# Reordered opening phase of the first feed-forward block: load order, summed squares for the row norms, and modulation, normalisation and first weight group interleaved two feature blocks at a time

A Trainium2 kernel in Tile, reviewed for correctness before it was run.

## The reference

~~~python
import math
import jax
import jax.numpy as jnp
from jax import lax
import numpy as np
D_MODEL = 1024
BATCH = 1
SEQ = 256
DEPTH = 2
GRID_W = 64
CTX_LEN = 256
N_MOD = 9
RMS_EPS = 1e-6
GN_EPS = 1e-6
D_FF = 2816
NA_HEADS = 8
NA_HEAD_DIM = 64
NA_WIDTH = NA_HEADS * NA_HEAD_DIM
WIN_R = 8
WIN_C = 16
HY_WIDTH = D_MODEL - NA_WIDTH
HY_BANDS = 8
HY_EMB = 1 + 2 * HY_BANDS
HY_ORDER = 64
HY_TARGET = 1e-2
HY_FAST_PCT = 0.3
HY_SLOW_PCT = 1.5
EVEN_IN = 3 * NA_WIDTH + 3 * HY_WIDTH
EVEN_CAT = NA_WIDTH + HY_WIDTH
RET_HEADS = 4
RET_KEY_DIM = D_MODEL // RET_HEADS
RET_VAL_DIM = 2 * RET_KEY_DIM
RET_QK = RET_HEADS * RET_KEY_DIM
RET_V = RET_HEADS * RET_VAL_DIM
RET_IN = 2 * RET_QK + 2 * RET_V
RET_CHUNK = 128
ROPE_BASE = 10000.0
kernel_name = "hybrid_na_hyena_retention_dit"
def rms_norm(x, gain):
    xf = x.astype(jnp.float32)
    y = xf * lax.rsqrt(jnp.mean(xf * xf, axis=-1, keepdims=True) + RMS_EPS)
    return (y * gain).astype(x.dtype)
def modulate(x, gain, shift, scale):
    return rms_norm(x, gain) * (1 + scale) + shift
def swiglu(h, w_in, w_out):
    a, b = jnp.split(h @ w_in, 2, axis=-1)
    return (jax.nn.silu(a) * b) @ w_out
def split_heads(t, n_heads):
    b, l, _ = t.shape
    return t.reshape(b, l, n_heads, -1).transpose(0, 2, 1, 3)
def merge_heads(t):
    b, h, l, d = t.shape
    return t.transpose(0, 2, 1, 3).reshape(b, l, h * d)
def axial_rope_tables(length, head_dim):
    t = jnp.arange(length)
    n_freq = head_dim // 4
    inv = ROPE_BASE ** (-jnp.arange(n_freq, dtype=jnp.float32) / n_freq)
    ang_r = (t // GRID_W).astype(jnp.float32)[:, None] * inv
    ang_c = (t % GRID_W).astype(jnp.float32)[:, None] * inv
    ang = jnp.concatenate([ang_r, ang_c], axis=-1)
    return jnp.cos(ang), jnp.sin(ang)
def apply_axial_rope(x, cos, sin):
    nf = x.shape[-1] // 4
    xr1, xr2, xc1, xc2 = jnp.split(x.astype(jnp.float32), 4, axis=-1)
    cr, cc = cos[:, :nf], cos[:, nf:]
    sr, sc = sin[:, :nf], sin[:, nf:]
    out = jnp.concatenate([xr1 * cr - xr2 * sr, xr1 * sr + xr2 * cr,
                           xc1 * cc - xc2 * sc, xc1 * sc + xc2 * cc], axis=-1)
    return out.astype(x.dtype)
def qk_norm(t, gain):
    tf = t.astype(jnp.float32)
    return (tf * lax.rsqrt(jnp.mean(tf * tf, axis=-1, keepdims=True) + RMS_EPS) * gain).astype(t.dtype)
def dense_attention(q, k, v):
    s = jnp.einsum('bhqd,bhkd->bhqk', q, k).astype(jnp.float32) * (q.shape[-1] ** -0.5)
    p = jax.nn.softmax(s, axis=-1).astype(v.dtype)
    return jnp.einsum('bhqk,bhkd->bhqd', p, v)
def neighbourhood_attention(q, k, v, k_ctx, v_ctx, rpb):
    b, h, length, d = q.shape
    rows = length // GRID_W
    wr = min(WIN_R, rows)
    q = q.reshape(b, h, rows, GRID_W, d)
    k = k.reshape(b, h, rows, GRID_W, d)
    v = v.reshape(b, h, rows, GRID_W, d)
    col = jnp.arange(GRID_W)
    col_start = jnp.clip(col - WIN_C // 2, 0, GRID_W - WIN_C)
    col_idx = col_start[:, None] + jnp.arange(WIN_C)[None, :]
    dc_idx = col_idx - col[:, None] + (WIN_C - 1)
    scale = d ** -0.5
    n_win = wr * WIN_C
    def row_block(r):
        rs = jnp.clip(r - wr // 2, 0, rows - wr)
        dr_idx = rs + jnp.arange(wr) - r + (WIN_R - 1)
        bias = rpb[:, dr_idx[None, :, None], dc_idx[:, None, :]].astype(jnp.float32)
        q_r = lax.dynamic_index_in_dim(q, r, axis=2, keepdims=False)
        k_w = jnp.take(lax.dynamic_slice_in_dim(k, rs, wr, axis=2), col_idx, axis=3)
        v_w = jnp.take(lax.dynamic_slice_in_dim(v, rs, wr, axis=2), col_idx, axis=3)
        s_win = jnp.einsum('bhqd,bhrqjd->bhqrj', q_r, k_w).astype(jnp.float32) * scale + bias
        s_ctx = jnp.einsum('bhqd,bhcd->bhqc', q_r, k_ctx).astype(jnp.float32) * scale
        s = jnp.concatenate([s_win.reshape(b, h, GRID_W, n_win), s_ctx], axis=-1)
        p = jax.nn.softmax(s, axis=-1).astype(v.dtype)
        p_win = p[..., :n_win].reshape(b, h, GRID_W, wr, WIN_C)
        return (jnp.einsum('bhqrj,bhrqjd->bhqd', p_win, v_w)
                + jnp.einsum('bhqc,bhcd->bhqd', p[..., n_win:], v_ctx))
    out = lax.map(row_block, jnp.arange(rows))
    return out.transpose(1, 2, 0, 3, 4).reshape(b, h, length, d)
def short_conv(u, w, b):
    up = jnp.pad(u, ((0, 0), (1, 1), (0, 0)))
    return up[:, :-2] * w[0] + up[:, 1:-1] * w[1] + up[:, 2:] * w[2] + b
def hyena_filter(length, fw1, fb1, fw2, fb2, fw3, fb3, fw4, freq):
    t = jnp.linspace(0.0, 1.0, length, dtype=jnp.float32)[:, None]
    w = 2.0 * math.pi * jnp.arange(length, dtype=jnp.float32)[:, None] / length
    bands = jnp.linspace(1e-4, HY_BANDS - 1, HY_BANDS, dtype=jnp.float32)
    emb = jnp.concatenate([t, jnp.cos(bands * w), -jnp.sin(bands * w)], axis=-1)
    h = jnp.sin(freq * (emb @ fw1 + fb1))
    h = jnp.sin(freq * (h @ fw2 + fb2))
    h = jnp.sin(freq * (h @ fw3 + fb3))
    h = (h @ fw4).astype(jnp.float32)
    max_decay = math.log(HY_TARGET) / HY_FAST_PCT
    min_decay = math.log(HY_TARGET) / HY_SLOW_PCT
    deltas = jnp.linspace(min_decay, max_decay, HY_WIDTH, dtype=jnp.float32)
    window = jnp.exp(-t * jnp.abs(deltas))
    h_fwd = h[:, :HY_WIDTH] * window
    h_bwd = h[:, HY_WIDTH:] * window
    return jnp.concatenate([h_fwd[:1] + h_bwd[:1], h_fwd[1:],
                            jnp.zeros((1, HY_WIDTH), jnp.float32), h_bwd[1:][::-1]], axis=0)
def long_conv(u, filt):
    length = u.shape[1]
    uf = jnp.fft.rfft(u.astype(jnp.float32), n=2 * length, axis=1)
    kf = jnp.fft.rfft(filt, n=2 * length, axis=0)
    return jnp.fft.irfft(uf * kf[None], n=2 * length, axis=1)[:, :length]
def hyena_operator(u, conv_w, conv_b, filter_params, d_bias):
    uc = short_conv(u, conv_w, conv_b)
    x0, x1, v = jnp.split(uc, 3, axis=-1)
    z = v * x1
    filt = hyena_filter(u.shape[1], *filter_params)
    y = long_conv(z, filt).astype(z.dtype) + z * d_bias
    return y * x0
def na_hyena_mixer(h_lat, h_ctx, w_in, w_out, q_gain, k_gain, rpb, conv_w, conv_b,
                   filter_params, d_bias, ctx_out):
    p_lat = h_lat @ w_in
    p_ctx = h_ctx @ w_in
    qa_l, ka_l, va_l = [split_heads(t, NA_HEADS) for t in jnp.split(p_lat[..., :3 * NA_WIDTH], 3, axis=-1)]
    qa_c, ka_c, va_c = [split_heads(t, NA_HEADS) for t in jnp.split(p_ctx[..., :3 * NA_WIDTH], 3, axis=-1)]
    k_c = qk_norm(ka_c, k_gain)
    a_lat = merge_heads(neighbourhood_attention(qk_norm(qa_l, q_gain), qk_norm(ka_l, k_gain), va_l,
                                                k_c, va_c, rpb))
    b_lat = hyena_operator(p_lat[..., 3 * NA_WIDTH:], conv_w, conv_b, filter_params, d_bias)
    o_lat = jnp.concatenate([a_lat, b_lat], axis=-1) @ w_out
    if not ctx_out:
        return o_lat, None
    a_ctx = merge_heads(dense_attention(qk_norm(qa_c, q_gain), k_c, va_c))
    b_ctx = hyena_operator(p_ctx[..., 3 * NA_WIDTH:], conv_w, conv_b, filter_params, d_bias)
    o_ctx = jnp.concatenate([a_ctx, b_ctx], axis=-1) @ w_out
    return o_lat, o_ctx
def retention_scan(q, k, v, log_gamma, state0):
    b, h, length, dk = q.shape
    dv = v.shape[-1]
    n = length // RET_CHUNK
    def chunks(a):
        return a.astype(jnp.float32).reshape(b, h, n, RET_CHUNK, a.shape[-1]).transpose(2, 0, 1, 3, 4)
    j = jnp.arange(RET_CHUNK, dtype=jnp.float32)
    diff = j[:, None] - j[None, :]
    lg = log_gamma.astype(jnp.float32)
    dmask = jnp.where(diff[None] >= 0, jnp.exp(lg[:, None, None] * jnp.maximum(diff, 0.0)[None]), 0.0)
    xi = jnp.exp(lg[:, None] * (j + 1.0))
    zeta = jnp.exp(lg[:, None] * (RET_CHUNK - 1.0 - j))
    g_chunk = jnp.exp(lg * RET_CHUNK)
    def step(state, inp):
        qc, kc, vc = inp
        inner = jnp.einsum('bhid,bhjd->bhij', qc, kc) * dmask
        o = (jnp.einsum('bhij,bhje->bhie', inner, vc)
             + jnp.einsum('bhid,bhde->bhie', qc, state) * xi[..., None])
        state = state * g_chunk[:, None, None] + jnp.einsum('bhjd,bhje->bhde', kc * zeta[..., None], vc)
        return state, o
    state, o = lax.scan(step, state0, (chunks(q), chunks(k), chunks(v)))
    return o.transpose(1, 2, 0, 3, 4).reshape(b, h, length, dv), state
def retention_mixer(h_lat, h_ctx, w_in, w_out, logit_f, logit_b, rope_cos, rope_sin, ctx_out):
    def project(hh):
        q, k, v, g = jnp.split(hh @ w_in, [RET_QK, 2 * RET_QK, 2 * RET_QK + RET_V], axis=-1)
        return (split_heads(q, RET_HEADS), split_heads(k, RET_HEADS) * (RET_KEY_DIM ** -0.5),
                split_heads(v, RET_HEADS), g)
    def output(y, g, dtype):
        mu = jnp.mean(y, axis=-1, keepdims=True)
        var = jnp.mean(jnp.square(y - mu), axis=-1, keepdims=True)
        y = merge_heads((y - mu) * lax.rsqrt(var + GN_EPS)).astype(dtype)
        return (jax.nn.silu(g) * y) @ w_out
    q_l, k_l, v_l, g_l = project(h_lat)
    q_l = apply_axial_rope(q_l, rope_cos, rope_sin)
    k_l = apply_axial_rope(k_l, rope_cos, rope_sin)
    q_c, k_c, v_c, g_c = project(h_ctx)
    lg_f = jax.nn.log_sigmoid(logit_f.astype(jnp.float32))
    lg_b = jax.nn.log_sigmoid(logit_b.astype(jnp.float32))
    zero = jnp.zeros((h_lat.shape[0], RET_HEADS, RET_KEY_DIM, RET_VAL_DIM), jnp.float32)
    flip = lambda a: jnp.flip(a, axis=2)
    o_cf, s_f = retention_scan(q_c, k_c, v_c, lg_f, zero)
    o_cb, s_b = retention_scan(flip(q_c), flip(k_c), flip(v_c), lg_b, zero)
    o_lf, _ = retention_scan(q_l, k_l, v_l, lg_f, s_f)
    o_lb, _ = retention_scan(flip(q_l), flip(k_l), flip(v_l), lg_b, s_b)
    o_lat = output(o_lf + flip(o_lb), g_l, h_lat.dtype)
    if not ctx_out:
        return o_lat, None
    o_ctx = output(o_cf + flip(o_cb), g_c, h_ctx.dtype)
    return o_lat, o_ctx
def setup_inputs(seed: int = 0) -> dict:
    key = jax.random.key(seed)
    ks = iter(jax.random.split(key, 40))
    def nrm(shape, scale):
        return scale * jax.random.normal(next(ks), shape, jnp.float32)
    d = D_MODEL
    n_even = (DEPTH + 1) // 2
    n_odd = DEPTH // 2
    gamma = 1.0 - 2.0 ** (-5.0 - np.arange(RET_HEADS))
    logit0 = jnp.asarray(np.log(gamma / (1.0 - gamma)), jnp.float32)
    return {
        "x": nrm((BATCH, SEQ, d), 1.0),
        "c": nrm((BATCH, d), 1.0),
        "ctx": nrm((BATCH, CTX_LEN, d), 1.0),
        "c_ctx": nrm((d,), 1.0),
        "w_mod": nrm((DEPTH, d, N_MOD * d), 0.5 * d ** -0.5),
        "b_mod": nrm((DEPTH, N_MOD * d), 0.02),
        "norm_gain": 1.0 + nrm((DEPTH, 3, d), 0.05),
        "ffn_a_in": nrm((DEPTH, d, 2 * D_FF), d ** -0.5),
        "ffn_a_out": nrm((DEPTH, D_FF, d), D_FF ** -0.5),
        "ffn_b_in": nrm((DEPTH, d, 2 * D_FF), d ** -0.5),
        "ffn_b_out": nrm((DEPTH, D_FF, d), D_FF ** -0.5),
        "even_in": nrm((n_even, d, EVEN_IN), d ** -0.5),
        "even_out": nrm((n_even, EVEN_CAT, d), EVEN_CAT ** -0.5),
        "na_q_gain": 1.0 + nrm((n_even, NA_HEAD_DIM), 0.05),
        "na_k_gain": 1.0 + nrm((n_even, NA_HEAD_DIM), 0.05),
        "na_rpb": nrm((n_even, NA_HEADS, 2 * WIN_R - 1, 2 * WIN_C - 1), 0.1),
        "hy_conv_w": nrm((n_even, 3, 3 * HY_WIDTH), 3 ** -0.5),
        "hy_conv_b": nrm((n_even, 3 * HY_WIDTH), 0.02),
        "hy_fw1": nrm((n_even, HY_EMB, HY_ORDER), HY_EMB ** -0.5),
        "hy_fb1": nrm((n_even, HY_ORDER), 0.1),
        "hy_fw2": nrm((n_even, HY_ORDER, HY_ORDER), HY_ORDER ** -0.5),
        "hy_fb2": nrm((n_even, HY_ORDER), 0.1),
        "hy_fw3": nrm((n_even, HY_ORDER, HY_ORDER), HY_ORDER ** -0.5),
        "hy_fb3": nrm((n_even, HY_ORDER), 0.1),
        "hy_fw4": nrm((n_even, HY_ORDER, 2 * HY_WIDTH), 0.05 * HY_ORDER ** -0.5),
        "hy_freq": 1.0 + nrm((n_even, HY_ORDER), 0.1),
        "hy_bias": nrm((n_even, HY_WIDTH), 0.5),
        "ret_in": nrm((n_odd, d, RET_IN), d ** -0.5),
        "ret_out": nrm((n_odd, RET_V, d), RET_V ** -0.5),
        "ret_logit_f": logit0 + nrm((n_odd, RET_HEADS), 0.1),
        "ret_logit_b": logit0 + nrm((n_odd, RET_HEADS), 0.1),
    }
def reference(x, c, ctx, c_ctx, w_mod, b_mod, norm_gain, ffn_a_in, ffn_a_out, ffn_b_in, ffn_b_out,
              even_in, even_out, na_q_gain, na_k_gain, na_rpb, hy_conv_w, hy_conv_b,
              hy_fw1, hy_fb1, hy_fw2, hy_fb2, hy_fw3, hy_fb3, hy_fw4, hy_freq, hy_bias,
              ret_in, ret_out, ret_logit_f, ret_logit_b):
    b = x.shape[0]
    rope_cos, rope_sin = axial_rope_tables(x.shape[1], RET_KEY_DIM)
    x_lat, x_ctx = x, ctx
    for i in range(DEPTH):
        last = i == DEPTH - 1
        mod_l = (jax.nn.silu(c) @ w_mod[i] + b_mod[i]).reshape(b, N_MOD, 1, D_MODEL)
        mod_c = (jax.nn.silu(c_ctx) @ w_mod[i] + b_mod[i]).reshape(N_MOD, 1, D_MODEL)
        x_lat = x_lat + 0.5 * mod_l[:, 2] * swiglu(modulate(x_lat, norm_gain[i, 0], mod_l[:, 0], mod_l[:, 1]),
                                                 ffn_a_in[i], ffn_a_out[i])
        x_ctx = x_ctx + 0.5 * mod_c[2] * swiglu(modulate(x_ctx, norm_gain[i, 0], mod_c[0], mod_c[1]),
                                              ffn_a_in[i], ffn_a_out[i])
        h_l = modulate(x_lat, norm_gain[i, 1], mod_l[:, 3], mod_l[:, 4])
        h_c = modulate(x_ctx, norm_gain[i, 1], mod_c[3], mod_c[4])
        if i % 2 == 0:
            e = i // 2
            filter_params = (hy_fw1[e], hy_fb1[e], hy_fw2[e], hy_fb2[e], hy_fw3[e], hy_fb3[e], hy_fw4[e], hy_freq[e])
            o_l, o_c = na_hyena_mixer(h_l, h_c, even_in[e], even_out[e], na_q_gain[e], na_k_gain[e], na_rpb[e],
                                      hy_conv_w[e], hy_conv_b[e], filter_params, hy_bias[e], not last)
        else:
            o = i // 2
            o_l, o_c = retention_mixer(h_l, h_c, ret_in[o], ret_out[o], ret_logit_f[o], ret_logit_b[o],
                                       rope_cos, rope_sin, not last)
        x_lat = x_lat + mod_l[:, 5] * o_l
        x_lat = x_lat + 0.5 * mod_l[:, 8] * swiglu(modulate(x_lat, norm_gain[i, 2], mod_l[:, 6], mod_l[:, 7]),
                                                 ffn_b_in[i], ffn_b_out[i])
        if not last:
            x_ctx = x_ctx + mod_c[5] * o_c
            x_ctx = x_ctx + 0.5 * mod_c[8] * swiglu(modulate(x_ctx, norm_gain[i, 2], mod_c[6], mod_c[7]),
                                                  ffn_b_in[i], ffn_b_out[i])
    return x_lat
_drawn_inputs = setup_inputs
def setup_inputs(seed=0):
    import zlib
    import numpy as np
    out = dict(_drawn_inputs(seed))
    spreads = {}
    factors = {'na_q_gain': 8.0,
     'na_k_gain': 8.0,
     'na_rpb': 41.912,
     'hy_conv_b': 8.0,
     'hy_fb1': 8.0,
     'hy_fb2': 8.0,
     'hy_fb3': 7.114,
     'hy_freq': 8.0}
    for name, (base, spread) in spreads.items():
        noise = np.random.default_rng([zlib.crc32(name.encode()), seed]).standard_normal(out[name].shape)
        drawn = base * np.exp(spread * noise) if base else spread * noise
        out[name] = jnp.asarray(drawn.astype(out[name].dtype))
    for name, factor in factors.items():
        out[name] = (out[name] * factor).astype(out[name].dtype)
    return out
~~~

## The kernel before

This version passed the check below.

Parts that the change does not touch are left out, as marked.

~~~python
import math
from contextlib import ExitStack
import numpy as np
import concourse.bass as bass
import concourse.tile as tile
from concourse import mybir
F32 = mybir.dt.float32
F32R = mybir.dt.float32r
BF16 = mybir.dt.bfloat16
AF = mybir.ActivationFunctionType
ALU = mybir.AluOpType
AX = mybir.AxisListType
P = 128
D = 1024
KB = D // P
L = 256
TOK = 2 * L
DFF = 2816
NJ = DFF // P
NH = NJ // 2
EPS = 1e-6
MAGIC = 12582912.0
TWO_PI = float(np.nextafter(np.float32(2 * math.pi), np.float32(0)))
LOG_SET = "natural_log_exp_and_others"
WSLOT = NH * P
C_GAIN = 0
C_BMOD = C_GAIN + 48
C_C2 = C_BMOD + 144
C_CONV = C_C2 + 16
C_QKG = C_CONV + 48
# ... lines 31 to 33 left out
C_FB = C_FW3 + 64
C_EMB = C_FB + 4
C_LOGIT = C_EMB + 256
C_ID = C_LOGIT + 8
C_ONE = C_ID + P
C_BLK = C_ONE + P
C_SEL = C_BLK + P
C_N = C_SEL + 2
def _mod_tiles():
    return [(l, i, b) for l, i in [(0, j) for j in range(2, 9)] + [(1, j) for j in range(9)] for b in range(KB)]
def body(ctx, tc, I, out):
    nc = tc.nc
    V, S, T, SY, G = nc.vector, nc.scalar, nc.tensor, nc.sync, nc.gpsimd
    wraw = ctx.enter_context(tc.tile_pool(name="wraw", bufs=4))
    whl = ctx.enter_context(tc.tile_pool(name="whl", bufs=4))
    modp = ctx.enter_context(tc.tile_pool(name="modp", bufs=2))
    one = ctx.enter_context(tc.tile_pool(name="one", bufs=1))
    pagep = ctx.enter_context(tc.tile_pool(name="pagep", bufs=1))
    sml = ctx.enter_context(tc.tile_pool(name="sml", bufs=6))
    psp = ctx.enter_context(tc.tile_pool(name="psp", bufs=7, space=bass.MemoryType.PSUM))
    pso = ctx.enter_context(tc.tile_pool(name="pso", bufs=1, space=bass.MemoryType.PSUM))
    ctx.enter_context(tc.manual_schedule())
    NPAGE = 58
# ... lines 57 to 59 left out
    def page(shape=None, dt=F32, name="page"):
        tag = free.pop(0)
        low[0] = min(low[0], len(free))
        t = pagep.tile(shape or [P, TOK], dt, tag=tag, name=name)
        held[id(t)] = (tag, t)
        return t
    def drop(*ts):
        for t in ts:
            free.append(held.pop(id(t))[0])
    def ps(shape=None, name="ps"):
        return psp.tile(shape or [P, 512], F32, tag="ps", name=name)
# ... lines 71 to 74 left out
    cst = one.tile([P, C_N], F32, name="cst")
# ... lines 76 to 78 left out
    epst = one.tile([P, 1], F32, name="epst")
    scb = one.tile([P, 2, D], F32, name="scb")
    junk = one.tile([P, D], BF16, name="junk")
    MOD = [one.tile([P, 9, KB, 2], F32, name=f"mod{l}") for l in range(2)]
    gst = [one.tile([P, KB, 2], F32, name=f"gs{i}") for i in range(2)]
    gate = one.tile([P, KB, 2], F32, name="gate")
# ... lines 85 to 105 left out
    def w_dma():
# ... lines 107 to 110 left out
        t = wraw.tile([P, WSLOT], F32, tag="raw", name="raw")
# ... lines 112 to 114 left out
    def w_split():
# ... lines 116 to 122 left out
        hi = whl.tile([P, WSLOT], F32R, tag="hi", name="whi")
        lo = whl.tile([P, WSLOT], F32R, tag="lo", name="wlo")
# ... lines 125 to 130 left out
    def w_halves():
# ... lines 132 to 136 left out
        hi = whl.tile([P, WSLOT], F32R, tag="hi", name="whi")
        lo = whl.tile([P, WSLOT], F32R, tag="lo", name="wlo")
# ... lines 139 to 150 left out
    def w_paged():
# ... lines 152 to 154 left out
        while wpos["dma"] <= i:
            w_dma()
        t = raws.pop(i)
        w = [[page(dt=F32R, name="wphi") for _ in range(2)], [page(dt=F32R, name="wplo") for _ in range(2)]]
        for j in range(2):
            split_to(t[:, j * 512:(j + 1) * 512], w[0][j], w[1][j])
        w_dma()
        return w
    def w_drop(w):
        if isinstance(w, list):
            drop(*w[0], *w[1])
    def mm3k(o, w, k, x, x0, x1):
        if isinstance(w, list):
            mm3(o, (w[0][k // 4], w[1][k // 4]), k % 4 * P, (k % 4 + 1) * P, x, x0, x1, k == 0, k == KB - 1)
        else:
            mm3(o, w, k * P, (k + 1) * P, x, x0, x1, k == 0, k == KB - 1)
    def mm3(o, w, c0, c1, x, x0, x1, start, stop):
        T.matmul(o, lhsT=w[0][:, c0:c1], rhs=x[0][:, x0:x1], start=start, stop=False)
        T.matmul(o, lhsT=w[0][:, c0:c1], rhs=x[1][:, x0:x1], start=False, stop=False)
        T.matmul(o, lhsT=w[1][:, c0:c1], rhs=x[0][:, x0:x1], start=False, stop=stop)
    mlist = _mod_tiles()
    mpos = {"dma": 0, "get": 0}
    mtile = {}
    def m_dma():
# ... lines 179 to 181 left out
        t = modp.tile([P, D], F32, tag="wm", name="wm")
# ... lines 183 to 185 left out
    def mod_step(n=1):
        for _ in range(n):
# ... lines 188 to 194 left out
            bcol = cst[:, C_BMOD + l * 72 + idx * 8 + b:C_BMOD + l * 72 + idx * 8 + b + 1]
            for s in range(1 if (l == 1 and idx >= 5) else 2):
                V.tensor_tensor_reduce(out=junk, in0=t, in1=scb[:, s, :], scale=1.0, scalar=bcol,
                                       op0=ALU.mult, op1=ALU.add,
# ... lines 199 to 201 left out
    def mod_need(l, idx):
        while mpos["get"] < len(mlist) and mlist[mpos["get"]][:2] <= (l, idx):
            mod_step()
    def gcol(l, n):
        return cst[:, C_GAIN + (l * 3 + n) * 8:C_GAIN + (l * 3 + n) * 8 + 8]
    X = [[None] * 4, [None] * 4]
# ... lines 208 to 211 left out
    def sumsq(s, m, late=None):
        if m == 0:
            acc[s] = page([P, L], name="acc")
            act(acc[s], xs(s, 0), AF.Square)
            return
        t = page([P, L], name="sq")
        act(t, xs(s, m), AF.Square)
        def add():
# ... lines 220 to 223 left out
        else:
            late.append(add)
    def rsqrt_steps(y, src, scale, n):
        m = page([P, n], name="rs_m")
# ... lines 228 to 236 left out
    def rsqrt(*a):
        for _ in rsqrt_steps(*a):
            pass
    def norm_mm(s):
        p = ps(name="ss")
        T.matmul(p[:, :L], lhsT=ones, rhs=acc[s], start=True, stop=True)
        drop(acc[s])
        return p
    def norm_chain(s, p):
        rr[s] = page([P, L], name="rr")
        return rsqrt_steps(rr[s], p[:, :L], 1.0 / D, L)
# ... lines 248 to 268 left out
    H = []
    def h_alloc():
        H.clear()
        for k in range(KB):
            H.append((page(dt=F32R, name="hhi"), page(dt=F32R, name="hlo")))
    def h_free():
        for a in H:
# ... lines 276 to 279 left out
    class Norm:
# ... lines 281 to 286 left out
        def steps(self, s):
            return norm_chain(s, norm_mm(s))
        def stream(self, s):
            for _ in self.steps(s):
                pass
        def blocks(self, s, ks):
            for k in ks:
                self.late.append(norm_h(s, k, self.l, self.n, hdst(s, k)))
                while len(self.late) > 1:
                    self.late.pop(0)()
# ... lines 297 to 301 left out
    def out_gemm(acts, nk, tiles_per_m, l, n, lat_only, norm, late_acts=None):
        per = nk // tiles_per_m
        def mm(p, c0, c1, w, x0, x1, lo=0, hi=nk):
            for k in range(lo, hi):
                wt = w[k // per]
                kk = k % per
                mm3(p[:, c0:c1], wt, kk * P, (kk + 1) * P, acts[k], x0, x1, k == 0, k == nk - 1)
        def evac(p, c0, s, m):
            late = []
# ... lines 311 to 318 left out
        ntail = 3 if nk == KB else 2
        last_full = KB - ntail if (norm and not lat_only) else KB
        for m in range(last_full):
            if m == 0 and late_acts:
                w = [w_get(2), w_get(1)]
            else:
                w = [w_get(min(3, (KB - m) * tiles_per_m - i + 1) if lat_only and norm else 3)
                     for i in range(tiles_per_m)]
            p = ps(name="po")
            cut = nk // 2 if m == 0 and late_acts else nk
            mm(p, 0, L if lat_only else TOK, w, 0, L if lat_only else TOK, 0, cut)
            if cut < nk:
                late_acts()
                mm(p, 0, L if lat_only else TOK, w, 0, L if lat_only else TOK, cut)
            if m == KB - 1 and lat_only and norm:
                wfirst.extend((w_get(0), w_get(0), w_paged(), w_paged()))
            late = evac(p, 0, 0, m)
            if not lat_only:
                late += evac(p, L, 1, m)
            run(late)
            if lat_only and norm and m > 2:
                scaled(norm, m)
                if m < 6:
                    scaled(norm, m - 3)
            if m == 2 and norm:
                norm.prep()
            if m < 4 or not norm:
                mod_step()
        if lat_only and norm:
            first_group_lat(norm)
            return
# ... lines 350 to 352 left out
        wfirst.extend(w_get(0) if i < 4 - ntail else w_paged() for i in range(3))
        pp = [ps(name="po") for _ in range(ntail)]
        for i in range(ntail):
            mm(pp[i], 0, L, [ws[i]], 0, L)
            run(evac(pp[i], 0, 0, last_full + i))
        cut = 5 if nk > KB else KB
        mm(pp[0], L, TOK, [ws[0]], L, TOK, 0, cut)
        norm.stream(0)
        mm(pp[0], L, TOK, [ws[0]], L, TOK, cut, nk)
        for i in range(1, ntail):
            mm(pp[i], L, TOK, [ws[i]], L, TOK)
        free_acts()
        h_alloc()
# ... lines 366 to 380 left out
    def first_group(norm, mid=None):
        w = list(wfirst)
        wfirst.clear()
        p = [ps(name="fg") for _ in range(4)]
        def mm(t, k, s):
            mm3k(p[t][:, s * L:(s + 1) * L], w[t], k, H[k], s * L, (s + 1) * L)
        for k in range(KB):
            for t in range(3):
                mm(t, k, 0)
            if k == 1:
                st = norm.steps(1)
                for kk in range(4, KB):
                    norm.blocks(0, (kk,))
                    next(st, None)
                norm.flush()
                norm.done(0)
                w.append(w_get(0))
                norm.blocks(1, range(KB))
                norm.flush()
# ... lines 400 to 430 left out
    def first_group_lat(norm):
        w = list(wfirst)
        wfirst.clear()
        p = [ps(name="fg") for _ in range(6)]
        def ahead(ks, ts=range(4)):
            for k in ks:
                for t in ts:
                    mm3k(p[t][:, :L + 2], w[t], k, U[k], 0, L + 2)
        ahead(range(3))
        w += [w_get(0), w_get(0)]
        st = norm.steps(0)
        next(st)
        ahead(range(3, KB))
        ahead(range(KB), (4, 5))
        for _ in st:
            pass
        free_acts()
        h_alloc()
# ... lines 449 to 458 left out
        cs = sml.tile([P, 6], F32, tag="cs", name="cs")
# ... lines 460 to 463 left out
        pre["first"] = q, cs
    def in_tile(n0=0, n1=TOK, ahead=3):
        w = w_get(ahead)
        p = ps(name="pi")
        for k in range(KB):
            mm3(p[:, n0:n1], w, k * P, (k + 1) * P, H[k], n0, n1, k == 0, k == KB - 1)
        return p
    def ffn(l, n, norm_in, norm_out, lat_only=False):
        w = L if lat_only else TOK
        for h in range(2):
            Gt = []
            def evac(pa, pb, shift=None):
# ... lines 476 to 485 left out
                drop(sg)
                Gt.append(g)
            j0 = 0
            if h == 0:
# ... lines 490 to 506 left out
            for j in range(j0, NH):
                pa = in_tile(0, w)
                pb = in_tile(0, w)
                evac(pa, pb)
                if next(FILT["gen"], True):
                    mod_step(2)
            if h == 1:
# ... lines 514 to 519 left out
    FILT = {}
# ... lines 521 to 530 left out
    def hyena_filter():
# ... lines 532 to 534 left out
        for i in range(3):
            p = ps(name="pf")
            if i == 0:
                T.matmul(p[:64, :L], lhsT=cst[:17, C_FW1:C_FW1 + 64], rhs=cst[:17, C_EMB:C_EMB + L],
# ... lines 539 to 552 left out
            yield
        fw4, win, dft, drow = FILT["in"]
        hs = [page(name="hsum") for _ in range(2)]
        hd = [page(name="hdif") for _ in range(2)]
        for i in range(2):
            pf = ps(name="pff"), ps(name="pfb")
            for j in range(2):
                T.matmul(pf[j], lhsT=h[:, i * P:(i + 1) * P], rhs=fw4[j], start=True, stop=True)
# ... lines 561 to 568 left out
            drop(hf, hb)
            yield False
        drop(h, drow, *fw4, *win)
        for i in range(2):
# ... lines 573 to 575 left out
        for nm, src, tab in (("r", hs, dft[0]), ("i", hd, dft[1])):
            for mb in range(2):
                p = ps(name="pspec")
                for tb in range(2):
                    w = [a[:, tb * 256:(tb + 1) * 256] for a in tab]
                    mm3(p, w, mb * P, (mb + 1) * P, src[tb], 0, TOK, tb == 0, tb == 1)
                o = page(name="spec")
                act(o, p, AF.Copy)
                FILT[nm, mb] = o
                yield True
            drop(*src[0], *src[1], *tab)
    def filter_loads():
        fw4 = page([64, TOK], name="fw4a"), page([64, TOK], name="fw4b")
        win = [page(name="win") for _ in range(2)]
        dft = [dft_load(i) for i in range(2)]
        drow = page([1, TOK], name="drow")
        FILT["in"] = fw4, win, dft, drow
        for i in range(2):
            SY.dma_start(out=fw4[i], in_=I["fw4"][:, i * TOK:(i + 1) * TOK])
            SY.dma_start(out=win[i], in_=I["win"][i])
        SY.dma_start(out=drow, in_=I["hyd"])
    FILT["gen"] = hyena_filter()
    lg = one.tile([P, 8], F32, name="lg")
    lg256 = one.tile([P, 8], F32, name="lg256")
    nlg = one.tile([P, 8], F32, name="nlg")
    nlb = nlg[:, 4:8]
    def decay_scalars():
        t8 = [one.tile([P, 8], F32, name=f"t8{i}") for i in range(4)]
        xl = cst[:, C_LOGIT:C_LOGIT + 8]
        V.tensor_scalar(out=t8[0], in0=xl, scalar1=-1.0, scalar2=None, op0=ALU.mult)
        V.tensor_tensor(out=t8[0], in0=xl, in1=t8[0], op=ALU.max)
        act(t8[1], t8[0], AF.Exp, scale=-1.0)
        V.tensor_scalar(out=t8[0], in0=t8[1], scalar1=2.0, scalar2=None, op0=ALU.add)
        V.reciprocal(out=t8[0], in_=t8[0])
        G.tensor_tensor(out=t8[1], in0=t8[1], in1=t8[0], op=ALU.mult)
        G.tensor_tensor(out=t8[2], in0=t8[1], in1=t8[1], op=ALU.mult)
        G.memset(t8[0], 1.0 / 17)
        for n in (15, 13, 11, 9, 7, 5, 3, 1):
            G.tensor_tensor(out=t8[0], in0=t8[0], in1=t8[2], op=ALU.mult)
            G.tensor_scalar(out=t8[0], in0=t8[0], scalar1=1.0 / n, scalar2=None, op0=ALU.add)
        G.tensor_tensor(out=t8[0], in0=t8[0], in1=t8[1], op=ALU.mult)
        G.tensor_scalar(out=t8[3], in0=xl, scalar1=-1.0, scalar2=0.0, op0=ALU.mult, op1=ALU.max)
        G.tensor_scalar(out=t8[0], in0=t8[0], scalar1=-2.0, scalar2=None, op0=ALU.mult)
        G.tensor_tensor(out=lg, in0=t8[0], in1=t8[3], op=ALU.subtract)
        G.tensor_scalar(out=lg256, in0=lg, scalar1=256.0, scalar2=None, op0=ALU.mult)
        G.tensor_scalar(out=nlg, in0=lg, scalar1=-1.0, scalar2=None, op0=ALU.mult)
    def start():
        SY.dma_start(out=cst, in_=I["cst"])
        for s in range(2):
            for m in range(4):
                X[s][m] = page(name=f"x{s}{m}")
                SY.dma_start(out=X[s][m], in_=I["xt"][s, m])
        wm = []
        def wm_dma(c):
            t = [page(name="wm0") for _ in range(KB)]
            for k in range(KB):
                SY.dma_start(out=t[k], in_=I["wm0"][c, k])
            wm.append(t)
        wm_dma(0)
        wm_dma(1)
        for _ in range(4):
            w_dma()
        V.memset(epst, EPS)
        c2 = page([P, KB, 32], name="c2")
        V.memset(c2, 0.0)
        act(c2[:, :, 0:2], cst[:, C_C2:C_C2 + 16].rearrange("p (k s) -> p k s", s=2), AF.Silu)
        def squares(s):
            sq = []
            for m in range(4):
                sq.append(page(name="sq"))
                act(sq[m], X[s][m], AF.Square)
            return sq
        next(FILT["gen"])
        sq = squares(0)
        next(FILT["gen"])
        sq1 = squares(1)
        p0 = ps(name="ss")
        for m in range(KB):
            if m == 3:
                next(FILT["gen"])
            T.matmul(p0[:, :L], lhsT=ones, rhs=sq[m // 2][:, (m % 2) * L:(m % 2 + 1) * L],
                     start=m == 0, stop=m == KB - 1)
        drop(*sq)
        S.preload_act_table_set(LOG_SET)
        for _ in norm_chain(0, p0):
            pass
        p1 = ps(name="ss")
        for m in range(KB):
            T.matmul(p1[:, :L], lhsT=ones, rhs=sq1[m // 2][:, (m % 2) * L:(m % 2 + 1) * L],
                     start=m == 0, stop=m == KB - 1)
        drop(*sq1)
        for _ in norm_chain(1, p1):
            pass
        pg = [ps(name="fg") for _ in range(4)]
        def mods(c):
            pm = ps(name="pmod")
            for r in range(2):
                for j in range(4):
                    T.matmul(pm[32 * j:32 * j + 32, :], lhsT=c2[:, 4 * r + j, :], rhs=wm[c][4 * r + j],
                             start=r == 0, stop=r == 1)
            drop(*wm[c])
            part = page(name="part")
            act(part, pm, AF.Copy)
            yield
            pt = pso.tile([P, 2, 2, 2], F32, tag="po", name="pmt")
            for q in range(4):
                T.matmul(pt[:, q // 2, q % 2, :], lhsT=part[:, q * P:(q + 1) * P], rhs=cst[:, C_SEL:C_SEL + 2],
                         start=True, stop=True)
            drop(part)
            f0 = 2 * c
            for idx in range(2):
                b0 = C_BMOD + 8 * idx + f0
                V.tensor_tensor(out=MOD[0][:, idx, f0:f0 + 2, :], in0=pt[:, idx],
                                in1=cst[:, b0:b0 + 2].unsqueeze(2).to_broadcast([P, 2, 2]), op=ALU.add)
            V.scalar_tensor_tensor(out=gst[0][:, f0:f0 + 2, :], in0=MOD[0][:, 1, f0:f0 + 2, :], scalar=1.0,
                                   in1=cst[:, C_GAIN + f0:C_GAIN + f0 + 2].unsqueeze(2).to_broadcast([P, 2, 2]),
                                   op0=ALU.add, op1=ALU.mult)
        xn = {}
        def normed(s, m):
            xn[s, m] = page([P, 2, L], name="xn")
            V.tensor_tensor(out=xn[s, m], in0=X[s][m].rearrange("p (b t) -> p b t", b=2),
                            in1=rr[s].unsqueeze(1).to_broadcast([P, 2, L]), op=ALU.mult)
        hn = {}
        def h_norm(fb):
            H.append((page(dt=F32R, name="hhi"), page(dt=F32R, name="hlo")))
            t = hn[fb] = page([P, 2, L], name="nh")
            for s in range(2):
                V.tensor_scalar(out=t[:, s, :], in0=xn[s, fb // 2][:, fb % 2, :], scalar1=gst[0][:, fb, s:s + 1],
                                scalar2=MOD[0][:, 0, fb, s:s + 1], op0=ALU.mult, op1=ALU.add)
            for s in range(2):
                act(hdst(s, fb)[0], t[:, s, :], AF.Copy)
            if fb % 2:
                drop(xn.pop((0, fb // 2)), xn.pop((1, fb // 2)))
        def h_low(fb):
            t = hn.pop(fb)
            for s in range(2):
                hi, lo = hdst(s, fb)
                V.tensor_tensor(out=lo, in0=t[:, s, :], in1=f(hi), op=ALU.subtract)
            drop(t)
        w = []
        def group(k, ts=range(4)):
            for t in ts:
                mm3(pg[t], w[t], k * P, (k + 1) * P, H[k], 0, TOK, k == 0, k == KB - 1)
        for m in range(2):
            for s in range(2):
                normed(s, m)
        g0, g1 = mods(0), mods(1)
        next(g0)
        next(g1)
        split = [w_halves() for _ in range(4)]
        w.append(next(split[0]))
        next(g0, None)
        h_norm(0)
        next(g1, None)
        h_norm(1)
        h_low(0)
        h_low(1)
        w += [next(split[i]) for i in range(1, 4)]
        next(split[0], None)
        h_norm(2)
        next(split[1], None)
        next(split[2], None)
        h_low(2)
        next(split[3], None)
        h_norm(3)
        h_low(3)
        for c in (2, 3):
            wm_dma(c)
        for t in range(4):
            for a in range(2):
                for k in range(2):
                    T.matmul(pg[t], lhsT=w[t][0][:, k * P:(k + 1) * P], rhs=H[k][a], start=k == 0 and a == 0, stop=False)
        for t in range(4):
            for k in range(2):
                T.matmul(pg[t], lhsT=w[t][1][:, k * P:(k + 1) * P], rhs=H[k][0], start=False, stop=False)
        filter_loads()
        hold[0] = False
        for _ in range(4):
            w_dma()
        SY.dma_start(out=scb, in_=I["cc"].partition_broadcast(P))
        decay_scalars()
        V.tensor_scalar(out=cst[:, C_QKG:C_QKG + 1], in0=cst[:, C_QKG:C_QKG + 1], scalar1=0.125, scalar2=None,
                        op0=ALU.mult)
        for c in (2, 3):
            group(2 * c - 2, (0, 1))
            for s in range(2):
                normed(s, c)
            g = mods(c)
            next(g)
            group(2 * c - 2, (2, 3))
            next(g, None)
            for b in (2 * c, 2 * c + 1):
                h_norm(b)
                h_low(b)
            group(2 * c - 1)
        drop(c2, *rr)
        w_split()
        w_split()
        act(scb.rearrange("p a b -> p (a b)"), scb.rearrange("p a b -> p (a b)"), AF.Silu)
        group(KB - 2)
        group(KB - 1)
        return pg
    nm = {(l, n): Norm(l, n) for l in range(2) for n in range(3)}
    ffn(0, 0, start, nm[0, 1])
    def mixer0(norm_in, norm_out):
        def conv(p, cb, name):
            u = page([P, 2, L], name=name)
            pv = p.rearrange("p (s t) -> p s t", s=2)
            col = [cst[:, C_CONV + i * 12 + cb:C_CONV + i * 12 + cb + 1] for i in range(4)]
            act(u.rearrange("p s t -> p (s t)"), p, AF.Identity, scale=col[1], bias=col[3])
            yield u
            V.scalar_tensor_tensor(out=u[:, :, 1:], in0=pv[:, :, :L - 1], scalar=col[0], in1=u[:, :, 1:],
                                   op0=ALU.mult, op1=ALU.add)
            V.scalar_tensor_tensor(out=u[:, :, :L - 1], in0=pv[:, :, 1:], scalar=col[2], in1=u[:, :, :L - 1],
                                   op0=ALU.mult, op1=ALU.add)
        qk = [[], []]
        vt = []
        x0c = []
        zT = []
        z = {}
        def qk_sq(p):
            sq = page(name="qsq"), page(dt=F32R, name="qsqhi"), page(dt=F32R, name="qsqlo")
            act(sq[0], p, AF.Square)
            act(sq[1], sq[0], AF.Copy)
            G.tensor_tensor(out=sq[2], in0=sq[0], in1=f(sq[1]), op=ALU.subtract)
            return sq
        def qk_norm(w, p, sq, pss):
            for n in range(2):
                T.matmul(pss, lhsT=blkr, rhs=sq[1 + n], start=n == 0, stop=n == 1)
            drop(*sq)
            y = page(name="qy")
            rsqrt(y, pss, 1.0 / 64, TOK)
            V.scalar_tensor_tensor(out=y, in0=p, scalar=cst[:, C_QKG + w:C_QKG + w + 1], in1=y,
                                   op0=ALU.mult, op1=ALU.mult)
            qk[w].append(y)
        def z_conv(j, p, first):
            c = conv(p, (4 if first else 8) + j, "x1c" if first else "vc")
            b = next(c)
            yield
            next(c, None)
            if first:
                z[j] = b
                return
            V.tensor_tensor(out=z[j], in0=z[j], in1=b, op=ALU.mult)
            drop(b)
        def z_trans(j):
            if not zT:
                zT.extend(page(name="zT") for _ in range(4))
            p = ps([P, 4, P], name="pzt")
            zz = z[j].rearrange("p s t -> p (s t)")
            for tb in range(4):
# ... lines 827 to 840 left out
        def qk_split(b):
            qks[b] = []
            for w in range(2):
                qks[b].append((page(dt=F32R, name="qkhi"), page(dt=F32R, name="qklo")))
                split_to(qk[w][b], *qks[b][w])
                drop(qk[w][b])
# ... lines 847 to 852 left out
        def scores_lat(b):
            bi = [bias.pop(2 * b + j) for j in range(2)]
            pl = [[ps(name="psc") for _ in range(2)] for _ in range(2)]
            for qb in range(2):
                pair_mm(b, pl[qb], qb * P, 0)
            prs = [[page(name="pr") for _ in range(2)] for _ in range(2)]
            mx = sml.tile([P, 8], F32, tag="mx", name="mx")
            sm = sml.tile([P, 8], F32, tag="sm", name="sm")
# ... lines 861 to 881 left out
        def scores_ctx(b):
            pc = [ps([P, 2, 256], name="pscc") for _ in range(2)]
            for qb in range(2):
                pair_mm(b, [p[:, qb, :] for p in pc], L + qb * P, L)
            prc = [page([P, 2, 256], name="prc") for _ in range(2)]
            mx = sml.tile([P, 8], F32, tag="mx", name="mx")
            sm = sml.tile([P, 8], F32, tag="sm", name="sm")
# ... lines 889 to 901 left out
        def transposes(prs, prc):
            pt = [page([P, 2, 256], name="pt") for _ in range(2)]
            for qb in range(2):
                p = ps([P, 4, P], name="ptp")
                for kb in range(4):
                    T.transpose(p[:, kb, :], prs[qb][:, kb * P:(kb + 1) * P], ident)
                for i in range(2):
# ... lines 909 to 911 left out
                    else:
                        act(dst, p[:, 2 * i:2 * i + 2, :], AF.Copy)
            p = ps([P, 2, 2, P], name="ptc")
            for qb in range(2):
                for kb in range(2):
# ... lines 917 to 921 left out
        def values(b, turned):
            po = pso.tile([P, 512], F32, tag="po", name="pao")
# ... lines 924 to 936 left out
        def attend(i):
            b, odd = divmod(i, 2)
            if odd and b - 1 in turned:
                values(b - 1, turned.pop(b - 1))
            if not odd and b - 1 in lat:
                prs, prc = lat.pop(b - 1)[0], con.pop(b - 1)[0]
                turned[b - 1] = [transposes(prs[j], prc[j]) for j in range(2)]
            if b < 4 and not odd:
                lat[b] = scores_lat(b)
                left.append(lat[b][1:])
            if b < 4 and odd:
                con[b] = scores_ctx(b)
                left.append(con[b][1:])
                for a in qks.pop(b):
                    drop(*a)
# ... lines 952 to 955 left out
        blkr = one.tile([P, P], F32R, name="blkr")
# ... lines 957 to 960 left out
        def qk_step(again=False):
            if todo:
                w, pp = todo.pop(0)
                sq = sqs.pop(0)
                if todo:
                    sqs.append(qk_sq(todo[0][1]))
                qk_norm(w, pp, sq, ps(name="qss") if again else pso.tile([P, 512], F32, tag="po", name="qss"))
        for i in range(4):
            todo.append((i % 2, in_tile()))
            qk_step()
            if i % 2:
                qk_step(True)
        pv = [ps(name="pv") for _ in range(4)]
        for c in range(2):
            w = [w_get(), w_get(2)]
            for tb in range(4):
                o = pv[tb][:, c * 256:(c + 1) * 256]
                hs_ = slice(tb * P, (tb + 1) * P)
                for k in range(KB):
                    wk = w[k // 4]
                    ws_ = slice(k % 4 * 256, (k % 4 + 1) * 256)
                    T.matmul(o, lhsT=H[k][0][:, hs_], rhs=wk[0][:, ws_], start=k == 0, stop=False)
                    T.matmul(o, lhsT=H[k][0][:, hs_], rhs=wk[1][:, ws_], start=False, stop=False)
                    T.matmul(o, lhsT=H[k][1][:, hs_], rhs=wk[0][:, ws_], start=False, stop=k == KB - 1)
                if c == 0 and tb in (0, 2):
                    qk_step()
        for tb in range(4):
            vt.append(page(name="vt"))
            act(vt[tb], pv[tb], AF.Copy)
        qk_split(0)
# ... lines 991 to 993 left out
        Y = {}
        def fwd(s, mb):
            pz = [ps(name="pz") for _ in range(2)]
            for i in range(2):
                for tb in range(2):
                    w = [a[:, tb * 256:(tb + 1) * 256] for a in dft[i]]
                    mm3(pz[i], w, mb * P, (mb + 1) * P, zT[2 * s + tb], 0, TOK, tb == 0, tb == 1)
            hr, hi = FILT["r", mb], FILT["i", mb]
            yr, yi, t = page(name="yr"), page(name="yi"), page(name="yt")
            V.tensor_tensor(out=yr, in0=pz[0], in1=hr, op=ALU.mult)
# ... lines 1004 to 1010 left out
        def inv(cb, s, p):
            for n in range(4):
                mb, i = n // 2, n % 2
                mm3(p[:, s * L:(s + 1) * L], Y[s, mb][i], cb * P, (cb + 1) * P, dft[2 + i],
                    mb * 256, (mb + 1) * 256, n == 0, n == 3)
        for i in range(12):
            p = in_tile()
            attend(i)
            if i < 8:
                ex, nor = left.pop(0)
                c = z_conv(i // 2, p, i % 2 == 0)
                next(c)
                ex()
                next(c, None)
                nor()
            else:
# ... lines 1027 to 1047 left out
        for i in range(2):
            t = page(dt=F32R, name="dfthi"), page(dt=F32R, name="dftlo")
            for x in range(2):
                act(t[x], raw[2 * i + x], AF.Copy)
                drop(raw[2 * i + x])
            dft.append(t)
        for mb in range(2):
            fwd(1, mb)
            if mb:
                for a in zT + dft[:2]:
                    drop(*a)
                drop(*[FILT[a, b] for a in "ri" for b in range(2)])
            for i in range(2):
                parted(Y[1, mb], i)
        py = [ps(name="py") for _ in range(4)]
        for s in range(2):
            for cb in range(4):
# ... lines 1065 to 1074 left out
        pend_free.extend(cat.values())
        out_gemm([cat[i] for i in range(KB)], KB, 1, 0, 1, False, norm_out)
    mixer0(nm[0, 1], nm[0, 2])
    ffn(0, 2, nm[0, 2], nm[1, 0])
    ffn(1, 0, nm[1, 0], nm[1, 1])
    def mixer1(norm_in, norm_out):
# ... lines 1081 to 1096 left out
        def k_evac(pa, pb):
# ... lines 1098 to 1100 left out
            act(kb[:, L:], pb[:, L:], AF.Copy)
            kT.append([ka, kb])
        p = first_group(norm_in)
        k_evac(p[0], p[1])
# ... lines 1105 to 1107 left out
        for h in range(4):
            pa, pb = in_tile(0, L), in_tile(0, L)
            q = page(name="qT")
            rope_to(q[:, :L], q[:, L:], pa[:, :L], pb[:, :L])
            qT.append(q)
            if h == 0:
                parted(kT[0], 0)
# ... lines 1115 to 1133 left out
        def tok_proj(ntb, po, w, kh):
            for tb in range(ntb):
                for k4 in range(4):
                    k = kh * 4 + k4
                    hs_ = slice(tb * P, (tb + 1) * P)
                    ws_ = slice(k4 * 256, (k4 + 1) * 256)
                    T.matmul(po[tb], lhsT=H[k][0][:, hs_], rhs=w[0][:, ws_], start=k == 0, stop=False)
                    T.matmul(po[tb], lhsT=H[k][0][:, hs_], rhs=w[1][:, ws_], start=False, stop=False)
                    T.matmul(po[tb], lhsT=H[k][1][:, hs_], rhs=w[0][:, ws_], start=False, stop=k == KB - 1)
        ro = []
        hd = {"D": decay(0)}
# ... lines 1145 to 1148 left out
        def scores(h):
            dl, dc = hd["D"]
            pt = [(page([P, 2, L], F32R, "phi"), page([P, 2, L], F32R, "plo")) for _ in range(2)]
            for i in range(2):
                p = ps([P, 2, L], name="pst")
                for kb in range(2):
                    tb = 2 * i + kb
                    for j in range(2):
                        mm3(p[:, kb, :], kT[h][j], tb * P, (tb + 1) * P, qT[h], j * L, (j + 1) * L, j == 0, j == 1)
                dd = (dl, dc)[i]
                V.scalar_tensor_tensor(out=dd, in0=p.rearrange("p a b -> p (a b)"), scalar=1.0 / 16, in1=dd,
# ... lines 1160 to 1170 left out
        def pv_norm(h, qb, pt, vh):
            p = ps(name="po")
            for kb in range(4):
                a = [pt[kb // 2][x][:, kb % 2, qb * P:(qb + 1) * P] for x in range(2)]
                T.matmul(p, lhsT=a[0], rhs=vh[kb][0], start=kb == 0, stop=False)
                T.matmul(p, lhsT=a[0], rhs=vh[kb][1], start=False, stop=False)
                T.matmul(p, lhsT=a[1], rhs=vh[kb][0], start=False, stop=kb == 3)
            st = sml.tile([P, 6], F32, tag="bn", name="bn")
            mv = sml.tile([P, 2], F32, tag="mv", name="mv")
            y = sml.tile([P, 4], F32, tag="gy", name="gy")
# ... lines 1181 to 1197 left out
        def o_trans(h, os):
            rot = [(page([P, 2, L], F32R, "rohi"), page([P, 2, L], F32R, "rolo")) for _ in range(2)]
            for qb in range(2):
                pt2 = ps([P, 4, P], name="pot")
                for j in range(4):
                    T.transpose(pt2[:, j, :], os[qb][:, j * P:(j + 1) * P], ident)
# ... lines 1204 to 1212 left out
        for h in range(4):
            if h < 3:
                qk_parts(h + 1)
            pv = [ps(name="pv") for _ in range(4)]
            for n in range(4):
                tiles(4, pv, n)
                if n == 0 and prev:
                    o_trans(h - 1, prev)
            vh = []
            for tb in range(4):
                vh.append((page(dt=F32R, name="vhi"), page(dt=F32R, name="vlo")))
                split_to(pv[tb], *vh[tb])
            pg = [ps(name="pg") for _ in range(2)]
            tiles(2, pg, 0)
            if h < 3:
                npt = scores(h + 1)
            tiles(2, pg, 1)
            os = [pv_norm(h, qb, pt, vh) for qb in range(2)]
            tiles(2, pg, 2)
            tiles(2, pg, 3)
            for a in vh + pt:
                drop(*a)
            for qb in range(2):
                gate_mul(os[qb], pg[qb])
            S.preload_act_table_set(LOG_SET)
            prev = os
# ... lines 1239 to 1255 left out
def _layout(inp):
# ... lines 1257 to 1271 left out
    cst[:, C_QKG] = np.tile(g["na_q_gain"][0], 2)
    cst[:, C_QKG + 1] = np.tile(g["na_k_gain"][0], 2)
# ... lines 1274 to 1294 left out
    def feat_tiles(w, n):
        K, C = w.shape
# ... lines 1297 to 1306 left out
    def tok_tiles(w):
        C = w.shape[1]
# ... lines 1309 to 1350 left out
def _build(nc, arrays):
    aps = {k: nc.dram_tensor(f"in_{k}_dram", a.shape, mybir.dt.from_np(a.dtype), kind="ExternalInput").ap()
           for k, a in arrays.items()}
    out = nc.dram_tensor("out_0_dram", (4, P, 512), F32, kind="ExternalOutput").ap()
# ... lines 1355 to 1366 left out
~~~

## The change

The opening phase should let TensorE start its first weight group sooner. The first two weight tiles are loaded ahead of the second modulation chunk, and each chunk of modulation, normalised activations and matmuls now runs as soon as its own two feature blocks exist. The row norms add the four squared tiles on VectorE first, so that each stream needs two ones-matmuls in place of eight. The filter tables, needed only later, are loaded at the end of the phase.

~~~diff
--- before.py
+++ after.py
@@ -631,11 +631,13 @@
             for k in range(KB):
                 SY.dma_start(out=t[k], in_=I["wm0"][c, k])
             wm.append(t)
         wm_dma(0)
+        w_dma()
+        w_dma()
         wm_dma(1)
-        for _ in range(4):
-            w_dma()
+        w_dma()
+        w_dma()
         V.memset(epst, EPS)
         c2 = page([P, KB, 32], name="c2")
         V.memset(c2, 0.0)
         act(c2[:, :, 0:2], cst[:, C_C2:C_C2 + 16].rearrange("p (k s) -> p k s", s=2), AF.Silu)
@@ -643,30 +645,27 @@
             sq = []
             for m in range(4):
                 sq.append(page(name="sq"))
                 act(sq[m], X[s][m], AF.Square)
+                if m % 2:
+                    V.tensor_tensor(out=sq[m - 1], in0=sq[m - 1], in1=sq[m], op=ALU.add)
+            V.tensor_tensor(out=sq[0], in0=sq[0], in1=sq[2], op=ALU.add)
             return sq
+        def row_norm(s, sq):
+            p = ps(name="ss")
+            for h in range(2):
+                T.matmul(p[:, :L], lhsT=ones, rhs=sq[0][:, h * L:(h + 1) * L], start=h == 0, stop=h == 1)
+            drop(*sq)
+            for _ in norm_chain(s, p):
+                pass
         next(FILT["gen"])
-        sq = squares(0)
+        sq0 = squares(0)
         next(FILT["gen"])
         sq1 = squares(1)
-        p0 = ps(name="ss")
-        for m in range(KB):
-            if m == 3:
-                next(FILT["gen"])
-            T.matmul(p0[:, :L], lhsT=ones, rhs=sq[m // 2][:, (m % 2) * L:(m % 2 + 1) * L],
-                     start=m == 0, stop=m == KB - 1)
-        drop(*sq)
+        next(FILT["gen"])
         S.preload_act_table_set(LOG_SET)
-        for _ in norm_chain(0, p0):
-            pass
-        p1 = ps(name="ss")
-        for m in range(KB):
-            T.matmul(p1[:, :L], lhsT=ones, rhs=sq1[m // 2][:, (m % 2) * L:(m % 2 + 1) * L],
-                     start=m == 0, stop=m == KB - 1)
-        drop(*sq1)
-        for _ in norm_chain(1, p1):
-            pass
+        row_norm(0, sq0)
+        row_norm(1, sq1)
         pg = [ps(name="fg") for _ in range(4)]
         def mods(c):
             pm = ps(name="pmod")
             for r in range(2):
@@ -712,69 +711,81 @@
                 hi, lo = hdst(s, fb)
                 V.tensor_tensor(out=lo, in0=t[:, s, :], in1=f(hi), op=ALU.subtract)
             drop(t)
         w = []
-        def group(k, ts=range(4)):
+        def pairs(ks, ts):
             for t in ts:
-                mm3(pg[t], w[t], k * P, (k + 1) * P, H[k], 0, TOK, k == 0, k == KB - 1)
-        for m in range(2):
-            for s in range(2):
-                normed(s, m)
-        g0, g1 = mods(0), mods(1)
-        next(g0)
-        next(g1)
+                for a in range(2):
+                    for k in ks:
+                        T.matmul(pg[t], lhsT=w[t][0][:, k * P:(k + 1) * P], rhs=H[k][a],
+                                 start=k == 0 and a == 0, stop=False)
+            for t in ts:
+                for k in ks:
+                    T.matmul(pg[t], lhsT=w[t][1][:, k * P:(k + 1) * P], rhs=H[k][0], start=False, stop=k == KB - 1)
+        for s in range(2):
+            normed(s, 0)
         split = [w_halves() for _ in range(4)]
+        g = mods(0)
+        next(g)
         w.append(next(split[0]))
-        next(g0, None)
+        next(g, None)
         h_norm(0)
-        next(g1, None)
         h_norm(1)
+        wm_dma(2)
+        w.append(next(split[1]))
         h_low(0)
         h_low(1)
-        w += [next(split[i]) for i in range(1, 4)]
         next(split[0], None)
+        next(split[1], None)
+        for s in range(2):
+            normed(s, 1)
+        pairs((0, 1), (0, 1))
+        g = mods(1)
+        next(g)
+        w.append(next(split[2]))
+        w.append(next(split[3]))
+        next(g, None)
         h_norm(2)
-        next(split[1], None)
+        h_norm(3)
+        h_low(2)
         next(split[2], None)
-        h_low(2)
         next(split[3], None)
-        h_norm(3)
         h_low(3)
-        for c in (2, 3):
-            wm_dma(c)
-        for t in range(4):
-            for a in range(2):
-                for k in range(2):
-                    T.matmul(pg[t], lhsT=w[t][0][:, k * P:(k + 1) * P], rhs=H[k][a], start=k == 0 and a == 0, stop=False)
-        for t in range(4):
-            for k in range(2):
-                T.matmul(pg[t], lhsT=w[t][1][:, k * P:(k + 1) * P], rhs=H[k][0], start=False, stop=False)
-        filter_loads()
+        wm_dma(3)
+        pairs((0, 1), (2, 3))
         hold[0] = False
         for _ in range(4):
             w_dma()
+        pairs((2, 3), (0, 1))
+        for s in range(2):
+            normed(s, 2)
+        g = mods(2)
+        next(g)
+        pairs((2, 3), (2, 3))
+        next(g, None)
+        for b in (4, 5):
+            h_norm(b)
+            h_low(b)
+        for s in range(2):
+            normed(s, 3)
+        pairs((4, 5), (0, 1))
+        g = mods(3)
+        next(g)
+        pairs((4, 5), (2, 3))
+        next(g, None)
+        for b in (6, 7):
+            h_norm(b)
+            h_low(b)
+        filter_loads()
         SY.dma_start(out=scb, in_=I["cc"].partition_broadcast(P))
         decay_scalars()
         V.tensor_scalar(out=cst[:, C_QKG:C_QKG + 1], in0=cst[:, C_QKG:C_QKG + 1], scalar1=0.125, scalar2=None,
                         op0=ALU.mult)
-        for c in (2, 3):
-            group(2 * c - 2, (0, 1))
-            for s in range(2):
-                normed(s, c)
-            g = mods(c)
-            next(g)
-            group(2 * c - 2, (2, 3))
-            next(g, None)
-            for b in (2 * c, 2 * c + 1):
-                h_norm(b)
-                h_low(b)
-            group(2 * c - 1)
         drop(c2, *rr)
         w_split()
         w_split()
         act(scb.rearrange("p a b -> p (a b)"), scb.rearrange("p a b -> p (a b)"), AF.Silu)
-        group(KB - 2)
-        group(KB - 1)
+        pairs((6, 7), range(4))
         return pg
     nm = {(l, n): Norm(l, n) for l in range(2) for n in range(3)}
     ffn(0, 0, start, nm[0, 1])
     def mixer0(norm_in, norm_out):
~~~

## The check

The check is the build for the chip, then a run in the instruction-level simulator with its race detector on. The run must end, and the outputs must be finite and agree with the reference within bounds. The ways it can end:

A. it passes
B. a data race: two accesses to the same memory (SBUF, PSUM or DRAM) that nothing orders, a PSUM bank conflict among them
C. a semaphore race: a wait that different increments can meet, or an increment or clear that is not ordered with a wait and can change what the wait sees
D. deadlock or hang: instructions wait on each other for ever, whether the build finds the cycle, the simulator stops, or the run times out
E. NaN or inf turns up in an output or on the way
F. wrong values: finite, but they differ from the reference by more than the check allows
G. a read of memory that was never written or still holds another tile's data, or an access out of bounds
H. the build refuses the kernel: no space, an operand or instruction that the hardware rules do not allow, or a check of the builder such as low-precision accumulation
I. the chip stops the program with an error

## The review, before the run

**Sum of squares.** `squares` folds `sq[1]` into `sq[0]`, `sq[3]` into `sq[2]`, then `sq[2]` into `sq[0]`. Each X page holds two feature blocks of 256 tokens. `sq[0]` therefore holds, per half, the sum over four blocks, and the matmuls over `h` in `range(2)` add both halves with `start=h == 0, stop=h == 1`. That covers all eight blocks. Only the fp32 summation order differs. All four pages are dropped once, after the matmuls.

**Accumulation in `pg`.** This is the riskiest part, because a wrong flag gives wrong numbers without an error (the Trainium skill, "PSUM — Partial Sum Buffer").
- The calls are (0,1), (2,3) and (4,5), each for t 0–1 and t 2–3, then (6,7) for `range(4)`. Every (t, k) occurs once, with three products: hi·hi, hi·lo, lo·hi.
- `start=k == 0 and a == 0` is the first write to each `pg[t]`, and no other matmul in the group has it.
- `stop=k == KB - 1` sits in the second loop, so it is the last write.
- Each `pg[t]` fills its own 2 KiB bank. The `pm` and `pt` groups that run between use other tiles, so they cannot clear its bits.

**Operands ready.**
- `pairs((0, 1), (0, 1))` follows the second `next` of `split[0]` and `split[1]`, so both weight halves are written. `pairs((0, 1), (2, 3))` follows the second `next` of splits 2 and 3.
- First `next` calls still run in order 0 to 3, so each generator takes the same weight tile.
- `h_norm(2c)` and `h_norm(2c+1)` follow the second `next(g, None)` of `mods(c)`, which writes `MOD[0]` and `gst[0]` at `f0 = 2 * c`. They also follow `normed(s, c)`.
- Each `h_low` precedes the pair that reads it. H is appended in order 0 to 7.
- `wm.append` still runs in order 0 to 3, and `mods(c)` is resumed only after its chunk is queued.

**Pages, 58 in all.** X (8), wm0 and wm1 (16), c2, about one filter page and two rr leave about 30. The count after `wm_dma(2)` is near 24, after `wm_dma(3)` near 22, and after `normed(s, 2)` near 20. It is back near 30 before `filter_loads`, which takes nine or so plus scratch. Every drop follows the last use in code order: `drop(c2, *rr)` comes after `mods(3)` and `normed(s, 3)`.

**PSUM slots.** At most four `pg` and one `pm` live together out of seven. The old order had two `pm` tiles. `pt` uses the single `pso` slot, one chunk after another.

**Weight slots and deadlock.** This place deserves the least trust. The two `w_split()` calls need a fifth and sixth hi/lo slot of four, freed only by `pairs((6, 7), range(4))`, which stands later in the code. The old version had the same shape with `group(KB - 1)`. The final pairs depend on H[6], H[7] and w[0..3], all written before the splits. None waits on the splits or on `act(scb...)`, so there is no cycle. Raw slots for weight tiles 4–7 are freed by the four finished splits before `hold[0] = False`.

**Sync queue.** The new order is wm0, w0, w1, wm1, w2, w3, wm2, wm3, w4–7, filter tables, scb. Any page or raw slot that a load waits for is released by earlier code, so the queue cannot block on itself.

**Filter generator.** It is still advanced three times before `filter_loads`. The fourth advance, in the `ffn` loop, reads `FILT["in"]` after `start` has set it. The third advance still precedes `S.preload_act_table_set(LOG_SET)`.

**Races.** All traffic goes through tracked tiles, with no hand-made semaphores. The `cst` scaling of `C_QKG` touches no column that the modulation reads.

**Left open.** The bodies of `dft_load` and `w_halves` are not shown. `dft_load`'s results are dropped as pages, and page supply is ample.

Chances: A 92%, B 1%, C 0.5%, D 2.5%, E 0.5%, F 1.5%, G 1%, H 1%, I 0%.

Forecast: A

## The result

The version passed the check. It also gave the right result on a Trainium2 chip.

## Which parts matter

Each of these was run through the same check:

- the change without its part at lines 635 to 637 (from `wm_dma(1)`) of the kernel before: passed the check
- the change without its part at lines 647 to 668 (from `return sq`) of the kernel before: passed the check

## Why

**Accumulation in `pg`.** The seven `pairs` calls cover the k pairs (0,1), (2,3) and (4,5) for tiles 0–1 and 2–3 separately, then (6,7) for `range(4)`. Each (t, k) gets its three products once.

`start=k == 0 and a == 0` is true only in the first call for each tile. `stop=k == KB - 1` falls on the last write. The Trainium skill ("PSUM — Partial Sum Buffer") states that a first-matmul flag clears the written-bits of the whole bank on the quadrants it writes. While a group is still accumulating, no other start may therefore fall on its bank and quadrants. `ps` gives each `pg[t]` 512 fp32 columns, which is one bank, and the groups in `pm` and `pt` lie in other tiles.

On a chip, a start tied to the first k of each call would discard the earlier pairs and leave finite wrong sums (not run).

**Operands before their readers.** `mods(c)` writes `MOD[0]` and `gst[0]` on its second `next`. `h_norm` of blocks 2c and 2c+1 follows it, and `h_low` completes each low part before the `pairs` call that reads it. Both halves of `split[0]` and `split[1]` are written before `pairs((0, 1), (0, 1))`. Splits 2 and 3 are finished before `pairs((0, 1), (2, 3))`.

Tile takes dependencies from code order. A `pairs` call placed above its `h_low` would therefore read a low part not yet written (not run).

**Row norms.** The three adds leave four blocks' squares in each half of `sq[0]`, and the two ones-matmuls add the halves. The order of the fp32 additions changes, and some of them move from TensorE to VectorE. The run without the part at lines 647 to 668 also passed, so both ways of summing fit the bounds.

**Pages.** `wm_dma(2)` comes after `mods(0)` has dropped its eight pages, and `wm_dma(3)` after `mods(1)` has done so. With 58 pages, the low point of the interleaved stretch is near 20 free. An empty list would make `free.pop(0)` fail during the build.

**Weight slots.** The two `w_split()` calls come first in code; the last readers of the four held hi/lo pairs, `pairs((6, 7), range(4))`, come after them. The fifth and sixth hi/lo writes wait for those matmuls. The matmuls read H[6], H[7] and w[0] to w[3], whose writes all stand before `w_split()`. The wait runs one way and ends. The version before had the same shape, with `group(KB - 1)` in place of the last `pairs`. A write of H[7] placed behind the splits on the same engine would have closed the cycle (not run).

**Filter generator.** `start` advances it three times, to the third `yield` of its first loop. The fourth advance reads `FILT["in"]` and happens in the loop of `ffn`, after `filter_loads()`. A fourth advance inside `start` before `filter_loads()` would find no such key during the build (not run).

**Load order.** The run without the part at lines 635 to 637 also passed, so the pass does not depend on the new place of `wm_dma(1)`.

**Not settled.** No run isolates the interleaving itself. The bodies of `w_dma`, `w_split`, `w_halves`, `hyena_filter` and `ffn` are partly left out, so queue, slot and generator details rest on their visible lines and calls and on the passes. No timing is shown, so any gain in speed is open.

## On a chip

The chip run gave the right result, so the simulator pass is confirmed here for that run. The Trainium skill ("PSUM — Partial Sum Buffer") says that written-bits persist from earlier kernels and that flag mistakes raise no error; the code answers this for `pg` with one `start` per bank. Whether the result holds under other timings or other inputs rests on nothing shown.

## The review in hindsight

The forecast was right. The deciding step was to count the `pairs` calls: "Every (t, k) occurs once, with three products", with one start and one stop per tile. Matching each call to the `next`, `h_norm` and `h_low` lines above it closed the other large risk.

The doubt about the two `w_split()` calls was handled well. The review placed the waiting writes before their releasing matmuls, listed what those matmuls need, and compared the shape with the version before.

One small weakness is in scope. The "Sync queue" order and "Raw slots for weight tiles 4–7 are freed by the four finished splits" also rest on parts of `w_dma` and `w_halves` that are left out. "Left open" names `w_halves` but not `w_dma`. The "At most four `pg` and one `pm`" count is right, but the review does not name the `ss` and filter tiles that use the same slots before `pg`. Neither point affects the outcome.

## What to carry to other kernels

When a matmul group is cut into pieces and interleaved with other work, count every (tile, k) pair once, and check that the group's start falls on its first write and its stop on its last, with no other start on its bank and quadrants in between. Then match each piece to the line that finishes its operands. Where a write needs a slot whose last reader stands later in the code, list what that reader needs and check that all of it is issued before the waiting write.
